# A change to a kernel

A Trainium2 kernel in Tile. Each change is traced through the code before it is run; then its result is given, and at the end why.

## The inputs

From the reference program:

~~~python
D_MODEL = 1024
BATCH = 1
SEQ = 256
DEPTH = 2
HEAD_DIM = 64
A_Q_HEADS = 8
A_KV_HEADS = 2
A_GROUP = A_Q_HEADS // A_KV_HEADS
WINDOW = 128
BLOCK = 128
ROPE_THETA = 500000.0
ROPE_DIM = HEAD_DIM // 4
A_WIDTH = A_Q_HEADS * HEAD_DIM
KV_WIDTH = A_KV_HEADS * HEAD_DIM
B_GROUPS = 8
B_GROUP_DIM = 64
B_WIDTH = B_GROUPS * B_GROUP_DIM
CHUNK = 128
EVEN_IN_WIDTH = A_WIDTH + 2 * KV_WIDTH + 2 * B_WIDTH
EVEN_MIX_WIDTH = A_WIDTH + B_WIDTH
POOL_WINDOWS = (2, 4, 8, 16)
POOL_GROUPS = len(POOL_WINDOWS)
POOL_WIDTH = D_MODEL
POOL_GROUP_DIM = POOL_WIDTH // POOL_GROUPS
MEM_LEN = 256
X_HEADS = 4
X_HEAD_DIM = D_MODEL // X_HEADS
N_EXPERTS = 16
N_EXPERT_GROUPS = 4
EXPERTS_PER_GROUP = N_EXPERTS // N_EXPERT_GROUPS
TOP_K = 2
D_EXPERT = D_MODEL // 2
ALPHA = (2.0 * DEPTH) ** 0.25
BETA = (8.0 * DEPTH) ** -0.25
LN_EPS = 1e-5
GRID_W = 64
CTX_LEN = 256
N_MIXERS = 3
Q_BLOCK = 128
ROPE_BASE = 10000.0
NORM_EPS = 1e-6
DIFF_DH = 64
DIFF_HEADS = D_MODEL // (2 * DIFF_DH)
def setup_inputs(seed=0):
    out = dict(first_inputs(seed))
    for name, value in second_inputs(seed + 1).items():
        if name != "x":
            out[name + "_2"] = value
    return out
def setup_inputs(seed=0):
    import zlib
    import numpy as np
    out = dict(_drawn_inputs(seed))
    spreads = {}
    factors = {'l0_sinks': 8.0,
     'l0_sgu_ln_b': 5.392,
     'ada_b_2': 3.25,
     'norm1_g_2': 8.0,
     'norm2_g_2': 6.848,
     'diff_q_norm_2': 8.0,
     'diff_k_norm_2': 8.0,
     'diff_lambda_q1_2': 64.0,
     'diff_lambda_k1_2': 64.0,
     'diff_lambda_q2_2': 8.0,
     'diff_lambda_k2_2': 8.0,
     'diff_subln_2': 8.0,
     'gqa_q_norm_2': 8.0,
     'gqa_k_norm_2': 8.0}
    for name, (base, spread) in spreads.items():
        noise = np.random.default_rng([zlib.crc32(name.encode()), seed]).standard_normal(out[name].shape)
        drawn = base * np.exp(spread * noise) if base else spread * noise
        out[name] = jnp.asarray(drawn.astype(out[name].dtype))
    for name, factor in factors.items():
        out[name] = (out[name] * factor).astype(out[name].dtype)
    return out
~~~

## The kernel

This version passes the check below. Parts that the changes do not touch are left out, as marked.

~~~python
import math
from contextlib import ExitStack
import numpy as np
import concourse.bass as bass
import concourse.tile as tile
from concourse import mybir
F32 = mybir.dt.float32
F32R = mybir.dt.float32r
I32 = mybir.dt.int32
AF = mybir.ActivationFunctionType
OP = mybir.AluOpType
AX = mybir.AxisListType.X
# ... lines 13 to 17 left out
SLOTS = 64
# ... lines 19 to 26 left out
def _axial(n_tokens, head_dim):
# ... lines 28 to 30 left out
    half = head_dim // 2
# ... lines 32 to 80 left out
        for nh in range(2):
# ... lines 82 to 109 left out
        for s, nm in enumerate("gb"):
# ... lines 111 to 132 left out
        for nm in ("gate", "up"):
# ... lines 134 to 176 left out
def _build(nc, tc, A, out, ctx, order, plan):
    V, S, T, G = nc.vector, nc.scalar, nc.tensor, nc.gpsimd
# ... lines 179 to 181 left out
    def big(shape, dt, nm):
        return bp.tile(shape, dt, tag="big", name=nm, bufs=8)
    def q4(shape, dt, nm):
        return bp.tile(shape, dt, tag="q4", name=nm, bufs=7)
    def s2(shape, dt, nm):
        return bp.tile(shape, dt, tag="s2", name=nm, bufs=8)
    def xt_(nm):
        return bp.tile([128, 1024], F32, tag="x", name=nm, bufs=4)
    def sm(n, nm, dt=F32):
        return sp.tile([128, n], dt, tag="sm" if n <= 8 else "sm2", name=nm, bufs=24 if n <= 8 else 12)
    def mm(shape, nm="mm", tag="A"):
        return pp.tile(shape, F32, tag=tag, name=nm, bufs=3)
    def tp(shape, nm="tp", tag="tp"):
        return pp.tile(shape, F32, tag=tag, name=nm, bufs=2 if tag == "tp" else 3)
# ... lines 196 to 198 left out
    ident = cst[:, C_ID:C_ID + 128]
# ... lines 200 to 202 left out
    def split(hi, lo, src, E=V, H=None):
        (H.tensor_copy if H else S.copy)(hi, src)
        E.tensor_sub(lo, src, hi.bitcast(F32))
# ... lines 206 to 213 left out
    class Stream:
        used, split, loaded, limit, lo, age, whole = 0, 0, 0, 2, (V, V), 0, 2
# ... lines 216 to 275 left out
    W.ready, W.raws, W.held = [], [], []
    def mm3(ps, sh, sl, mh, ml, start, stop_):
        T.matmul(ps, sh, mh, start=start, stop=False)
        T.matmul(ps, sh, ml, start=False, stop=False)
        T.matmul(ps, sl, mh, start=False, stop=stop_)
    def rsqrt(v, n, nm, V=V):
# ... lines 282 to 297 left out
    def tm_half(pss, ts_, xh, xl, halves, k0, nk, width=512):
# ... lines 299 to 306 left out
        pss = [mm([128, 512], f"{name}{t}", tag) for t in range(T_)]
# ... lines 308 to 315 left out
        ps = mm([128, 2, 256], nm)
# ... lines 317 to 362 left out
    def add_ln(idx, x_old, wname, xh, xl, nm, before, between, after, mid=None):
        gb = ln_gb(idx, nm)
        tt = big([128, 2, 1024], F32, nm + "tt")
        st = [sm(16, nm + "st") for _ in range(2)]
        pss, hs = ln_first(tt, st, x_old, wname, xh, xl, mid)
# ... lines 368 to 380 left out
    def ln_acc(tt, st, x_old, t, nh, ps, mid=None):
# ... lines 382 to 386 left out
    def ln_first(tt, st, x_old, wname, xh, xl, mid=None):
        pss = tm_w(wname, (0, 1), xh, xl, mid=mid)
        for t in range(2):
            ln_acc(tt, st, x_old, t, 0, pss[t])
        pss = [mm([128, 512], f"{wname}n{t}", "B") for t in range(2)]
# ... lines 392 to 394 left out
    def add_ln_router(l, x_old, wname, xh, xl, nm):
        gb = ln_gb(3 * l + 1, nm)
        tt = big([128, 2, 1024], F32, nm + "tt")
        st = [sm(16, nm + "st") for _ in range(2)]
        pss, hs = ln_first(tt, st, x_old, wname, xh, xl)
        zh, zl = big([128, 2, 1024], F32R, "zh"), big([128, 2, 1024], F32R, "zl")
# ... lines 401 to 403 left out
        def turn(t, kq):
            p = ps_T[t, kq] = tp([128, 4, 128])
            for i in range(4):
                k = 4 * kq + i
                T.transpose(p[:, i], tt[:, t, k * 128:(k + 1) * 128], ident)
        def turned(t, kq):
            split(th[:, 4 * kq:4 * kq + 4, t * 128:t * 128 + 128], tl[:, 4 * kq:4 * kq + 4, t * 128:t * 128 + 128],
                  ps_T.pop((t, kq)))
        def logits(t):
            for i, s in enumerate((th, tl)):
# ... lines 414 to 416 left out
        def unit(t):
# ... lines 418 to 420 left out
            S.copy(zh[:, t], tt[:, t])
        def rest():
            unit(1)
            for t in range(2):
                G.tensor_sub(zl[:, t], tt[:, t], zh[:, t].bitcast(F32))
            for t in range(2):
                for i, op in enumerate((OP.mult, OP.add)):
                    G.tensor_tensor(tt[:, t], tt[:, t], gb[:, i], op=op)
        ps_T = {}
        S.activation(gb, gb, AF.Copy, scale=ALPHA)
# ... lines 431 to 435 left out
        stats.append(ln_moments(nm, st[0]))
# ... lines 437 to 444 left out
        pl = mm([128, 2, 32], "logit", "B")
# ... lines 446 to 448 left out
        stats.append(ln_moments(nm, st[1]))
# ... lines 450 to 454 left out
        for t, (m, r) in enumerate(stats):
# ... lines 456 to 458 left out
        return tt, zh, zl, lg, rest
# ... lines 460 to 464 left out
    def ada_half(l, j, r, tag):
        w = W.get(f"ada{l}", 2 * j + r, True)
        if r == 0:
            ada_rows.append(mm([128, 512], "ada", tag))
        ps = ada_rows[0]
# ... lines 470 to 475 left out
        row = s2([128, 512], F32, "adar")
        S.copy(row, ps)
        def finish():
            p = mm([128, 4, 128], "adat", tag)
            for b in range(4):
                T.transpose(p[:, b], row[:, b * 128:b * 128 + 128], ident)
# ... lines 482 to 490 left out
        ada_ends.append(finish)
    def ada_gain(l, half):
        a = ada[l][:, 3 * half + 1]
        g = prm[:, (P_N1, P_N2)[half] + 8 * l:(P_N1, P_N2)[half] + 8 * l + 8]
        for c in range(2):
            V.scalar_tensor_tensor(a[:, c], a[:, c], 1.0, g, op0=OP.add, op1=OP.mult)
    def ada_gate(l, half, tag):
        p = mm([128, 128], "gT", tag)
        T.transpose(p[:16], ada[l][:, 3 * half + 2].rearrange("p x k -> p (x k)"), ident)
        gr = s2([128, 128], F32, "gr")
        V.tensor_copy(gr[:16], p[:16])
        G.dma_start(gscr[l][half], gr[:16])
    def gate_row(l, i, c):
        g = q4([128, 1024], F32, "gate") if i == 0 else big([128, 2, 1024], F32, "gate")[:, 0]
# ... lines 505 to 509 left out
    def ada_go(n=1, tag="A"):
# ... lines 511 to 521 left out
    def load_mem(E=V, H=None):
        h, l = big([128, 8, 256], F32R, "memTh"), big([128, 8, 256], F32R, "memTl")
        raw = W.get("memT", 0, True)
        for q in range(4):
            src = raw[q // 2][:, 512 * (q % 2):512 * (q % 2) + 512].rearrange("p (k c) -> p k c", k=2)
            split(h[:, 2 * q:2 * q + 2], l[:, 2 * q:2 * q + 2], src, E, H)
# ... lines 528 to 533 left out
    else:
        W.used = W.split = W.loaded = 1
# ... lines 536 to 539 left out
        for q in range(4):
            c = slice(512 * q, 512 * q + 512)
            nc.sync.dma_start(rx[:, c], A["xT"][:, c])
            nc.sync.dma_start(rwk[:, c], A["w_in0"][0][:, c])
        for q in range(4):
            d, c = (slice(None), slice(2 * q, 2 * q + 2)), slice(512 * (q % 2), 512 * (q % 2) + 512)
            split(xh[d], xl[d], rxv[d])
            hi, lo = wkv[q // 2]
            split(hi[:, c], lo[:, c], rwk[:, 512 * q:512 * q + 512])
    pkv = [mm([128, 256], f"pkv{t}", "B") for t in range(2)]
    tm_half(pkv, (0, 1), fmt(xh), fmt(xl), wkv, 0, 8, 256)
    W.load(2)
    nc.sync.dma_start(posi, A["pos"])
    nc.sync.dma_start(cst, A["cst"])
# ... lines 554 to 567 left out
    V.tensor_tensor(rc, rc, ang, op=OP.max)
# ... lines 569 to 571 left out
    V0 = s2([128, 2, 256], F32, "V0")
    qks = []
    for t in range(2):
        V0v = V0[:, t].rearrange("p (h d e) -> p h d e", h=2, d=2)
        vsrc = pkv[t][:, 128:].rearrange("p (h e) -> p h e", h=2)
        for d in range(2):
            S.copy(V0v[:, :, d], vsrc)
        qk = q4([128, 12, 64], F32, "qk")
        V.tensor_copy(qk[:, 8:10], pkv[t][:, :128].rearrange("p (h e) -> p h e", h=2))
        qks.append(qk)
    pq = tm_w("w_in0", (1, 2), fmt(xh), fmt(xl))
    msk = q4([128, 1024], F32, "msk")[:, :M_N]
    nc.sync.dma_start(msk, A["msk"])
    nc.sync.dma_start(prm, A["prm"])
    nc.sync.dma_start(rows, A["rows"][:, :R_LAM].to_broadcast([128, R_LAM]))
    kds = []
    for t in range(2):
        qk = qks[t]
        S.copy(qk[:, :8].rearrange("p h e -> p (h e)"), pq[t])
        cb = rc[:, 8 * t:8 * t + 8][:, None, :].to_broadcast([128, 10, 8])
        sb = rs[:, 8 * t:8 * t + 8][:, None, :].to_broadcast([128, 10, 8])
        ra, rb = s2([128, 10, 2, 8], F32, "ra"), s2([128, 10, 2, 8], F32, "rb")
# ... lines 594 to 598 left out
        kd = s2([128, 2, 2, 64], F32, "kd")
        for d in range(2):
            V.tensor_copy(kd[:, :, d], qk[:, 8:10])
        kds.append(kd)
    ug = q4([128, 2, 8, 64], F32, "ug")
    pbu = tm_w("w_in0", (3, 4), fmt(xh), fmt(xl))
    wg = q4([128, 8, 128], F32, "wg")
    nc.sync.dma_start(wg, A["sguwT"].rearrange("p (g t) -> p g t", g=8))
    rw = s2([128, 128], F32, "rwraw")
    nc.sync.dma_start(rw, A["router"])
    qkT = big([128, 6, 256], F32, "qkT")
    for t in range(2):
        for half in range(2):
            n = 4 if half == 0 else 2
            p = tp([128, 4, 128])
            for i in range(n):
                src = qks[t][:, 2 * i:2 * i + 2].rearrange("p h e -> p (h e)") if half == 0 else \
                    kds[t][:, i].rearrange("p d e -> p (d e)")
                T.transpose(p[:, i], src, ident)
            S.copy(qkT[:, 4 * half:4 * half + n, t * 128:(t + 1) * 128], p[:, :n])
# ... lines 619 to 622 left out
    for t in range(2):
        W_ = (1 + t) * 128
        Sc = big([128, 8, 256], F32, "Sc")
        for hp in range(4):
            ps = mm([128, 2, 256], "sc", "B")
            h0 = 4 * (hp // 2) + hp % 2
            b = slice((hp % 2) * 64, (hp % 2) * 64 + 64)
# ... lines 630 to 638 left out
        V.tensor_tensor(m, m, sink, op=OP.max)
# ... lines 640 to 644 left out
        Scs.append(Sc)
        dens.append((den, es))
# ... lines 647 to 652 left out
    vt = q4([128, 2, 8, 64], F32, "vt")
    trio = cp.tile([128, 2, 128], F32R, name="trio")
    S.copy(trio, msk[:, M_TRI:M_TRI + 256].rearrange("p (a b) -> p a b", a=2))
    rwhl, rwgb, raff = [], [], []
    for l in range(2):
        hl, gb = cp.tile([128, 8, 32], F32R, name=f"rwhl{l}"), s2([128, 8, 32], F32, "rwgb")
# ... lines 659 to 662 left out
        split(hl[:, :, :16], hl[:, :, 16:], gb[:, :, :16], G, G)
        rwhl.append(hl)
        rwgb.append(gb)
    def router_affine():
        for l in range(2):
            ps = mm([128, 32], "raff", "B")
# ... lines 669 to 673 left out
            raff.append(r)
# ... lines 675 to 683 left out
    def mem_k(l, j, kT):
        ps = fm_chunk(f"xk{l}", j, memh, meml, "memk")
        S.copy(kT[:, 2 * j:2 * j + 2], ps)
    def mem_v(l, nh, vm):
        pss = [mm([128, 512], f"memv{t}") for t in range(2)]
        for i in range(2):
# ... lines 690 to 692 left out
            if i == 1:
                for t in range(2):
                    S.copy(vm[:, t, nh * 512:nh * 512 + 512], pss[t])
# ... lines 696 to 703 left out
    vg = q4([128, 8, 2, 64], F32, "vg")
    units = [(0, 0, 0), (0, 1, 0), (1, 0, 0), (1, 0, 1), (1, 1, 0), (1, 1, 1)]
    PTs, po0 = {}, {}
    def turn0(u):
        t, kh, kc = units[u]
        p = tp([128, 4, 128])
        for i in range(4):
            T.transpose(p[:, i], Scs[t][:, kh * 4 + i, kc * 128:(kc + 1) * 128], ident)
        PTs[u] = s2([128, 4, 128], F32, "PT0")
        S.copy(PTs[u], p)
    def values0(u):
        t, kh, kc = units[u]
        if kc == 0:
            po0[t, kh] = mm([128, 4, 128], "a0", "B")
        po = po0[t, kh]
        T.matmul(po, V0[:, kc, kh * 128:(kh + 1) * 128], PTs[u], start=kc == 0, stop=kc == t)
        if kc == t:
            for o in range(2):
                b = slice(o * 64, o * 64 + 64)
                d = (b, slice(2 * kh, 2 * kh + 2), slice(t * 128, t * 128 + 128))
                split(mh[d], ml[d], po[b, o::2])
    def gate_norm():
# ... lines 726 to 729 left out
        V.tensor_reduce(mu, vf, axis=AX, op=OP.add)
        V.tensor_scalar_mul(mu, mu, 1.0 / 64)
        V.tensor_tensor(vf, vf, bc(mu), op=OP.subtract)
        sq = q4([128, 16, 64], F32, "sq")
        S.activation(sq, vf, AF.Square)
        yield
        V.tensor_reduce(var, sq, axis=AX, op=OP.add)
        V.tensor_scalar(var, var, 1.0 / 64, LN_EPS, op0=OP.mult, op1=OP.add)
        r = rsqrt(var, 16, "sgr")
        V.tensor_tensor(vf, vf, bc(r), op=OP.mult)
        yield
        V.tensor_tensor(vt, vt, gb(0), op=OP.mult)
# ... lines 742 to 749 left out
    sg_gb = q4([128, 2, 512], F32, "sggb")
    nc.sync.dma_start(sg_gb, A["sguln"].to_broadcast([128, 1024]).rearrange("p (a b) -> p a b", a=2))
# ... lines 752 to 758 left out
    for t in range(2):
        nc.sync.dma_start(x[t], A["x"][t])
# ... lines 761 to 769 left out
    pmx = [mm([128, 4, 2, 64], "pmx", "B") for _ in range(2)]
# ... lines 771 to 773 left out
    for t in range(2):
        for q in range(2):
            u = ug[:, t, 4 * q:4 * q + 4]
            tmp = s2([128, 4, 64], F32, "gtmp")
# ... lines 778 to 780 left out
    def gate_T():
        for t in range(2):
            p = tp([128, 4, 128])
            uf = ug[:, t].rearrange("p g c -> p (g c)")
            for i in range(4):
                T.transpose(p[:, i], uf[:, i * 128:(i + 1) * 128], ident)
            d = (slice(None), slice(4, 8), slice(t * 128, t * 128 + 128))
            split(mh[d], ml[d], p)
    V.memset(csil, 0.0)
    S.activation(csil[:, :, :2], prm[:, P_C:P_C + 16].rearrange("p (k c) -> p k c", c=2), AF.Silu)
    def cross(l, x, xh, xl, kT, vm, mid):
        qT = big([128, 8, 256], F32, "xqT")
        for j in range(4):
            ps = fm_chunk(f"xq{l}", j, xh, xl, "xq")
            S.copy(qT[:, 2 * j:2 * j + 2], ps)
# ... lines 796 to 799 left out
        for t in range(2):
            ts_ = slice(t * 128, t * 128 + 128)
            mx, sums = sm(4, "xmx"), sm(4, "xsum")
            for hp in range(2):
                ps = mm([128, 2, 256], "xs", "B")
# ... lines 805 to 810 left out
                P = Ps[t, hp] = s2([128, 2, 256], F32, "xP")
# ... lines 812 to 820 left out
        for t in range(2):
            ts_ = slice(t * 128, t * 128 + 128)
            for hp in range(2):
                p = tp([128, 2, 2, 128])
                for mc in range(2):
                    for i in range(2):
                        T.transpose(p[:, mc, i], Ps[t, hp][:, i, mc * 128:mc * 128 + 128], ident)
                for mc in range(2):
                    (S.copy if mc else V.tensor_copy)(PT[:, mc, 2 * hp:2 * hp + 2, ts_], p[:, mc])
        W.ahead()
        oh, ol = big([128, 8, 256], F32R, "xoh"), big([128, 8, 256], F32R, "xol")
        for h in range(4):
            ps = mm([128, 2, 256], "xo", "B")
# ... lines 834 to 837 left out
            split(oh[:, 2 * h:2 * h + 2], ol[:, 2 * h:2 * h + 2], ps)
        return add_ln_router(l, x, f"xo{l}", fmt(oh), fmt(ol), f"ln2_{l}")
    def exp_exact(e, d, n):
        kf, r, p, sc = (sm(n, "ex" + c) for c in "krps")
        V.tensor_scalar(kf, d, 1.44269504088896341, 12582912.0, op0=OP.mult, op1=OP.add)
# ... lines 843 to 848 left out
        V.tensor_scalar(sc.bitcast(I32), kf, 127.0, 8388608.0, op0=OP.add, op1=OP.mult)
        V.scalar_tensor_tensor(e, p, 1.0, sc, op0=OP.add, op1=OP.mult)
    def gather(l, k, ps, zh, zl, P, dst):
        ks = slice(k * 128, k * 128 + 128)
        for i, z in enumerate((zh, zl)):
            for t in range(2):
                T.matmul(ps, z[:, t, ks], P[:, t], start=i + t == 0, stop=i + t == 2)
        c = P_LN + 16 * (3 * l + 1) + k
        S.activation(dst, ps, AF.Identity, scale=prm[:, c:c + 1], bias=prm[:, c + 8:c + 9])
    def route(l, x):
        tt, zh, zl, lg, rest = x
# ... lines 860 to 866 left out
        V.tensor_reduce(mx, r3(lg), axis=AX, op=OP.max)
# ... lines 868 to 872 left out
        V.tensor_reduce(den, r3(e), axis=AX, op=OP.add)
        V.reciprocal(den, den)
        V.tensor_tensor(r3(sc), r3(e), b16(den), op=OP.mult)
        V.tensor_tensor(r3(bi), r3(sc), rows[:, None, R_BIAS:R_BIAS + 16].to_broadcast([128, 2, 16]), op=OP.add)
        ada_go(2)
        gt, eq = s2([128, 8, 4, 4], F32, "rgt"), s2([128, 8, 4, 4], F32, "req")
# ... lines 879 to 881 left out
        V.tensor_tensor(gt, b_o, b_s, op=OP.is_gt)
        V.tensor_tensor(eq, b_o, b_s, op=OP.is_equal)
        V.tensor_tensor(eq, eq, tri4, op=OP.mult)
        V.tensor_tensor(gt, gt, eq, op=OP.add)
        rank, sel, bs, gs = sm(32, "rank"), sm(32, "sel"), sm(32, "bs"), sm(8, "gs")
        V.tensor_reduce(g4(rank), gt, axis=AX, op=OP.add)
        V.tensor_scalar(sel, rank, 2.0, None, op0=OP.is_lt)
        V.tensor_tensor(bs, bi, sel, op=OP.mult)
        V.tensor_reduce(gs, g4(bs), axis=AX, op=OP.add)
        gm, ge, gsel = sm(2, "gm"), sm(8, "ge"), sm(8, "gsel", F32R)
        gs2, ge2, gsel2 = (a.rearrange("p (t g) -> p t g", t=2) for a in (gs, ge, gsel))
        b4 = lambda a: a[:, :, None].to_broadcast([128, 2, 4])
        V.tensor_reduce(gm, gs2, axis=AX, op=OP.max)
        for t in range(2):
            V.scalar_tensor_tensor(ge2[:, t], gs2[:, t], gm[:, t:t + 1], cst[:, C_DESC:C_DESC + 4],
                                   op0=OP.is_equal, op1=OP.mult)
        V.tensor_reduce(gm, ge2, axis=AX, op=OP.max)
        V.tensor_tensor(gsel2, ge2, b4(gm), op=OP.is_equal)
        W.limit = 0
        esel = sm(32, "esel", F32R)
        V.tensor_tensor(g4(esel), g4(sel), gsel.bitcast(F32)[:, :, None].to_broadcast([128, 8, 4]), op=OP.mult)
        pos = mm([128, 32], "pos", "B")
        tri, one = trio[:, 0], trio[:, 1]
        T.matmul(pos[:, :16], tri, esel[:, :16], start=True, stop=True)
        T.matmul(pos[:, 16:], one, esel[:, :16], start=True, stop=False)
        T.matmul(pos[:, 16:], tri, esel[:, 16:], start=False, stop=True)
        tot = mm([128, 16], "tot", "A")
        for t in range(2):
            T.matmul(tot, one, esel[:, 16 * t:16 * t + 16], start=t == 0, stop=t == 1)
        eself = esel.bitcast(F32)
        ofi, ofint = sm(1, "ofi"), cp.tile([128, 1], I32, name=f"ofint{l}")
        V.tensor_reduce(ofi, tot, axis=AX, op=OP.max)
        V.tensor_scalar(ofint, ofi, SLOTS + 0.5, None, op0=OP.is_gt)
        pm = sm(32, "posm")
        V.scalar_tensor_tensor(pm, pos, 1.0, eself, op0=OP.add, op1=OP.mult)
        ada_end()
        Pm = [q4([128, 2, 512], F32R, "Pm") for _ in range(2)]
        for h in range(2):
            for t in range(2):
                e0 = 16 * t + 8 * h
                V.tensor_tensor(Pm[h][:, t].rearrange("p (e s) -> p e s", e=8),
                                iota[:, None, :SLOTS].to_broadcast([128, 8, SLOTS]),
                                pm[:, e0:e0 + 8][:, :, None].to_broadcast([128, 8, SLOTS]), op=OP.is_equal)
        def weights():
            comb, cd = sm(32, "comb"), sm(2, "cd")
            V.tensor_tensor(comb, sc, eself, op=OP.mult)
            V.tensor_reduce(cd, r3(comb), axis=AX, op=OP.add)
# ... lines 929 to 934 stand in the diff
            for k in ks:
                gather(l, k, mm([128, 512], "gat", tags[k % 2]), zh, zl, Pm[h], xg[h][k // 4][:, k % 4])
        W.limit = 2
        W.load(len(order))
        gather_half(0, range(8))
        return xg, gather_half, Pm, comb, tt
    def hidden_T(hm):
        p = tp([128, 4, 128])
        for i in range(4):
            T.transpose(p[:, i], hm[:, i * 128:(i + 1) * 128], ident)
        hT = s2([128, 4, 128], F32, "hT")
        S.copy(hT, p)
        return hT
    def gated(pg, pu, cgc):
        sg, hm = s2([128, 512], F32, "sg"), s2([128, 512], F32, "hm")
        S.activation(sg, pg, AF.Silu)
        V.scalar_tensor_tensor(hm, pu, cgc, sg, op0=OP.mult, op1=OP.mult)
        return hm
    def out_split(po):
        oh, ol = q4([128, 1024], F32R, "oh"), q4([128, 1024], F32R, "ol")
        for nh in range(2):
            c = slice(nh * 512, nh * 512 + 512)
            split(oh[:, c], ol[:, c], po[nh])
        return oh, ol
    def scatter(oh, ol, lhs, tt, t, tags=("tp", "B")):
        for nh in range(2):
            c = slice(nh * 512, nh * 512 + 512)
            ps = tp([128, 512], "sct", tags[nh])
            T.matmul(ps, lhs, oh[:, c], start=True, stop=False)
            T.matmul(ps, lhs, ol[:, c], start=False, stop=True)
            V.tensor_add(tt[:, t, c], tt[:, t, c], ps)
    def overflow(l, ofint, pm, weights, tt, zh, zl):
        if plan:
            return
# ... lines 969 to 1027 stand in the diff
        hm, hT, o = {}, {}, {}
        def first(p, nm):
            ps = mm([128, 512], "p" + nm[0])
            h, b = divmod(p, 4)
            for c in range(4):
                w = W.get(f"{nm}{l}", (p, c), True)
                for kk in range(2):
                    k = 2 * c + kk
                    for s in range(2):
                        T.matmul(ps[64 * s:64 * s + 64], xg[h][k // 4][:, k % 4, 128 * b + 64 * s:128 * b + 64 * s + 64],
                                 w[s][:, kk * 512:kk * 512 + 512], start=k == 0, stop=k == 7)
                W.load(len(order))
            return ps
        def down(p, hT):
            po = [mm([128, 512], f"po{nh}", "B") for nh in range(2)]
            for k in range(4):
                w = W.get(f"down{l}", (p, k), True)
                for nh in range(2):
                    for s in range(2):
                        T.matmul(po[nh][64 * s:64 * s + 64], hT[:, k, 64 * s:64 * s + 64],
                                 w[s][:, nh * 512:nh * 512 + 512], start=k == 0, stop=k == 3)
                W.load(len(order))
            return out_split(po)
        def back(p, t, *tags):
            scatter(*o[p], PT[p // 4][:, p % 4, t], tt, t, *tags)
        W.spare.update(big=1)
        for p in range(9):
            if p == 4:
                W.spare["big"] = 3
            if p == 8:
                W.spare.update(w=0, big=0, x=1 - l, q=1 - l)
                W.lo = V, G
            if p < 8:
                pg = first(p, "gate")
            if p == 0:
                gather_half(1, range(4), "BB")
                pc = mm([128, 128], "pc", "B")
                for q in range(8):
                    for t in range(2):
                        T.matmul(pc[:, 16 * q:16 * q + 16], Pm[q // 4][:, t, 128 * (q % 4):128 * (q % 4) + 128].bitcast(F32),
                                 comb[:, 16 * t:16 * t + 16], start=t == 0, stop=t == 1)
                cg = cp.tile([128, 8], F32, name=f"cg{l}")
                for s in range(2):
                    V.tensor_copy(cg[64 * s:64 * s + 64], pc[64 * s:64 * s + 64, s:s + 127:18])
            else:
                hT[p - 1] = hidden_T(hm.pop(p - 1))
            if p > 1:
                back(p - 2, 0)
            if p < 8:
                pu = first(p, "up")
                hm[p] = gated(pg, pu, cg[:, p:p + 1])
            if p == 0:
                gather_half(1, range(4, 8), "BB")
                for h in range(2):
                    for t in range(2):
                        ps = tp([128, 4, 128])
                        for i in range(4):
                            T.transpose(ps[:, i], Pm[h][:, t, i * 128:i * 128 + 128].bitcast(F32), ident)
                        S.copy(PT[h][:, :, t], ps)
# ... lines 1087 to 1090 left out
            if p:
                o[p - 1] = down(p - 1, hT.pop(p - 1))
# ... lines 1093 to 1110 left out
    last, tt = moe(0, x, {8: lambda: next(mk)})
# ... lines 1112 to 1128 left out
    G.dma_start(band.rearrange("p a b c -> p (a b c)"), A["band"].bitcast(F32R))
    invc = q4([128, 4, 256], F32, "invc")
    G.dma_start(invc, A["invc"].rearrange("p (g t) -> p g t", g=4))
    hh, hl = big([128, 2, 1024], F32R, "h1h"), big([128, 2, 1024], F32R, "h1l")
    for nh in range(2):
        pss = tm_w("w_in1", (2 * nh, 2 * nh + 1), fmt(xh), fmt(xl), tag="AB"[nh])
        for t in range(2):
            c = slice(nh * 512, nh * 512 + 512)
            split(hh[:, t, c], hl[:, t, c], pss[t])
# ... lines 1138 to 1141 left out
    def pool_out(g):
        split(ph[:, 2 * g:2 * g + 2], pl_[:, 2 * g:2 * g + 2], pfs[g])
    for g in range(4):
        ps = mm([128, 2, 256], "pool", "AB"[g % 2])
        for i in range(2):
            c = slice((2 * g + i) * 128, (2 * g + i) * 128 + 128)
# ... lines 1148 to 1152 left out
        pf = s2([128, 2, 256], F32, "pf")
        V.tensor_tensor(pf, ps, invc[:, g][:, None, :].to_broadcast([128, 2, 256]), op=OP.mult)
        pfs.append(pf)
# ... lines 1156 to 1163 left out
        ps = mm([128, 2, 256], "mapd")
# ... lines 1165 to 1187 left out
    def lhs_of(hT):
        return tuple((lambda k, t, h=h: h[k // 4][:, k % 4, t * 128:(t + 1) * 128]) for h in hT)
    def square_sum(ss, t, hf=None):
        junk = s2([128, 512], F32, "junk")
        for h in ((0, 1) if hf is None else (hf,)):
            S.activation(junk, xs4[t][:, 512 * h:512 * h + 512], AF.Square, accum_out=ss[:, t, h:h + 1])
    def rms_r(ss, xc, nm, E=V):
# ... lines 1195 to 1198 left out
    def rms_z(ss, xc, nm, E=V):
        r = rms_r(ss, xc, nm, E)
        z = []
        for t in range(2):
            zt = q4([128, 1024], F32, nm + "z")
            E.tensor_scalar_mul(zt, xs4[2 * xc + t], r[:, t:t + 1])
            z.append(zt)
# ... lines 1206 to 1209 left out
    def rms_steps(l, half, xc, hT, z):
        sA, sB = 3 * half + 1, 3 * half
        for kp in range(4):
            p = tp([128, 2, 2, 128])
            for i in range(2):
                for t in range(2):
                    c = (2 * kp + i) * 128
                    T.transpose(p[:, i, t], z[t][:, c:c + 128], ident)
            f = s2([128, 2, 256], F32, "hf")
# ... lines 1219 to 1222 left out
            d = (slice(None), slice(2 * kp % 4, 2 * kp % 4 + 2), slice(256 * xc, 256 * xc + 256))
            V.tensor_copy(hT[0][kp // 2][d], f)
            V.tensor_sub(hT[1][kp // 2][d], f, hT[0][kp // 2][d].bitcast(F32))
            yield
    def rms_tile(l, half, hT, ss, t):
        v, z = sm(1, "rtv"), q4([128, 1024], F32, "rtz")
# ... lines 1229 to 1232 left out
        a = ada[l][:, 3 * half:3 * half + 2, 0]
        for kp in range(4):
            p, f = tp([128, 2, 128]), s2([128, 2, 128], F32, "hf")
            for i in range(2):
                c = (2 * kp + i) * 128
                T.transpose(p[:, i], z[:, c:c + 128], ident)
# ... lines 1239 to 1241 left out
            d = (slice(None), slice(2 * kp % 4, 2 * kp % 4 + 2), slice(t * 128, t * 128 + 128))
            V.tensor_copy(hT[0][kp // 2][d], f)
            V.tensor_sub(hT[1][kp // 2][d], f, hT[0][kp // 2][d].bitcast(F32))
        yield
    def rope_tables(name, dh, off, E=V):
        n = dh // 4
        raw = s2([128, 2, 2, dh], F32, "rtraw")
        G.dma_start(raw.rearrange("p a b c -> p (a b c)"), A[name])
        gains = s2([128, 2, dh], F32, "gains")
        G.dma_start(gains.rearrange("p a b -> p (a b)"), A["rows"][:, off:off + 2 * dh].to_broadcast([128, 2 * dh]))
        yield
        tabs = []
        both = q4([128, 2, 2, 2, 128], F32, "tb") if dh == 128 else None
        for i in range(2):
            tb = bp.tile([128, 2, 2, dh], F32, tag="tb", name="tb", bufs=2) if dh == 64 else both[:, i]
# ... lines 1257 to 1263 left out
            tabs.append(tb)
        yield tabs
    def rotate(qs, nt, nh, t0, dh, tb, E=V):
        n = dh // 4
        sq = s2([128, 512], F32, "rot")[:, :nt * nh * dh].rearrange("p (t h d) -> p t h d", t=nt, h=nh)
# ... lines 1269 to 1276 left out
    def residual(ps, t, nh, gate, ss=None, E=V):
        c = slice(512 * nh, 512 * nh + 512)
        tmp = s2([128, 512], F32, "rtmp")
        V.tensor_tensor(tmp, ps, gate[t // 2][:, c], op=OP.mult)
# ... lines 1281 to 1286 left out
    def lambda_():
        lt, ls = s2([128, 2, 64], F32, "lt"), sm(2, "ls")
        lr = s2([128, 4, 64], F32, "lr4")
        G.dma_start(lr, A["rows"][:, R_LAM:R_LAM + 256].to_broadcast([128, 256]).rearrange("p (a b) -> p a b", b=64))
        V.tensor_tensor(lt, lr[:, 0:2], lr[:, 2:4], op=OP.mult)
        V.tensor_reduce(ls, lt, axis=AX, op=OP.add)
# ... lines 1293 to 1296 left out
    class Quarter:
        def __init__(self, qd):
            self.qd, self.w, self.ps, self.todo = qd, {}, {}, []
            self.T = [[q4([128, 2, 512], F32R, f"d{a}T")] for a in "qk"]
            if qd == 2:
                lo = [wp.tile([128, 1024], F32R, tag=t, name=t, bufs=6) for t in ("wh", "wl")]
            else:
                both = big([128, 2, 1024], F32R, "dlo")
                lo = both[:, 0], both[:, 1]
            for i in range(2):
                self.T[i].append(lo[i].rearrange("p (h t) -> p h t", h=2))
            self.v = q4([128, 4, 256], F32, "dv")
            self.rq, self.ss = sm(16, "drq"), {}
        def half(self, part, xc, t, last):
# ... lines 1311 to 1315 left out
            for i, (hi, lo) in enumerate(self.w[part]):
                for kk in range(4):
                    k, c = 4 * i + kk, slice(kk * 256, kk * 256 + 256)
# ... lines 1319 to 1326 left out
        def end(self, part, xc, ps):
            if part == 2:
                S.copy(self.v[:, 2 * xc:2 * xc + 2], ps)
                return
            qs, sq = s2([128, 2, 4, 64], F32, "qs"), s2([128, 512], F32, "qsq")
            S.copy(qs.rearrange("p t h d -> p t (h d)"), ps)
# ... lines 1333 to 1341 left out
            self.todo.append([0, part, xc, qs, r if part else None])
# ... lines 1343 to 1348 left out
        def turn(self, age=0):
            self.scale(2 * age)
            while self.todo and self.todo[0][0] >= age * (1 + self.todo[0][1]):
                _, part, xc, qs, _ = self.todo.pop(0)
                p = tp([128, 2, 2, 128])
                qf = qs.rearrange("p t (h m) d -> p t h (m d)", h=2)
                for h in range(2):
                    for t in range(2):
                        T.transpose(p[:, h, t], qf[:, t, h], ident)
# ... lines 1358 to 1363 left out
                else:
                    split(hi, lo, p)
    class Unit:
        po, rs, os = {}, {}, []
# ... lines 1368 to 1370 left out
        def scores(self):
# ... lines 1372 to 1375 left out
            pss = [mm([128, 512], "dsc", "B")[:, :n] for _ in range(2)]
            for m, ps in enumerate(pss):
                b = slice(64 * m, 64 * m + 64)
# ... lines 1379 to 1384 left out
            for m in range(2):
                P = s2([128, 512], F32, "dP")
                S.activation(P[:, :n], pss[m], AF.Exp, bias=mx[:, m:m + 1], scale=rq[:, m:m + 1],
                             accum_out=self.sums[:, m:m + 1])
                self.P.append(P)
# ... lines 1390 to 1398 left out
        def turn(self):
            p = tp([128, 4, 128])
            for kc in range(self.nk):
                T.transpose(p[:, kc], self.P[0][:, kc * 128:(kc + 1) * 128], ident)
            S.copy(self.P[1][:, :self.nk * 128], p[:, :self.nk].rearrange("p a b -> p (a b)"))
        def values(self):
            key = self.Q.qd, self.h
            if key not in self.po:
                self.po[key] = mm([128, 4, 128], "po2")
            po = self.po[key]
            for kc in range(self.nk):
                T.matmul(po[:, self.ti], self.P[1][:, kc * 128:(kc + 1) * 128],
                         self.Q.v[:, self.k0 + kc, self.h * 128:self.h * 128 + 128],
                         start=kc == 0, stop=kc == self.nk - 1)
            if self.ti == 1:
                g = self.finish(self.po.pop(key), self.rs.pop(key))
                next(g)
                self.os.append(g)
        def finish(self, po, rs):
            b4 = lambda a: a[:, :, None].to_broadcast([128, 4, 128])
            os_, sq, ss = q4([128, 4, 128], F32, "os"), s2([128, 4, 128], F32, "osq"), sm(4, "oss")
            V.tensor_tensor(os_, po, b4(rs), op=OP.mult)
# ... lines 1421 to 1428 left out
            p = tp([128, 4, 128])
            for t in range(4):
                T.transpose(p[:, t], os_[:, t], ident)
# ... lines 1432 to 1441 left out
    def swiglu(l, xcs, hT, fills, end, hooks={}):
        nt = 2 * len(xcs)
        n = 128 * nt
        tiles = order4[-nt:]
# ... lines 1446 to 1451 left out
        def products(ps, hi, lo, cs):
            for k in range(8):
                c = slice(k * 128, k * 128 + 128)
                h_, l_ = (h[k // 4][:, k % 4, cs] for h in hT)
# ... lines 1456 to 1458 left out
        def chunk(j, first=None):
            w = W.get(f"gu{l}", j)
            pss = [mm([128, 512], "fg"), mm([128, 512], "fu")]
            if first is None:
                for ps, (hi, lo) in zip(pss, w):
                    products(ps, hi, lo, slice(0, n))
            else:
                for ps, (hi, lo) in zip(pss, w):
                    products(ps, hi, lo, slice(256, 512))
                first()
                for ps, (hi, lo) in zip(pss, w):
                    products(ps, hi, lo, slice(0, 256))
            W.ahead()
            sg = s2([128, 512], F32, "fsg")
            S.activation(sg[:, :n], pss[0][:, :n], AF.Silu)
            V.tensor_tensor(sg[:, :n], pss[1][:, :n], sg[:, :n], op=OP.mult)
            hd = hid[j] = q4([128, 2, 512], F32R, "hid")
            split(hd[:, 0, :n], hd[:, 1, :n], sg[:, :n])
        def down_half(ps, t, j, half, i0, i1):
            hi, lo = half
            ts_ = slice(t * 128, t * 128 + 128)
            for i in range(2):
                c = slice(i * 512, i * 512 + 512)
                mm3(ps, hid[j + i][:, 0, ts_], hid[j + i][:, 1, ts_], hi[:, c], lo[:, c],
                    i == 0 and i0, i == 1 and i1)
        chunk(0, fills)
        ada_step()
        chunk(1)
        ada_end()
        gate = {xc: gate_row(l, 1, xc) for xc in xcs}
        k0 = 0
        for b, nk in enumerate(FFN_BLOCKS):
            for j in range(k0 + 1 + (b == 0), k0 + nk + (b < 3)):
                chunk(j)
                if l == 0 and j in (5, 11, 17):
                    ada_go(2, "B")
            if b < 3:
                for nh in range(2):
                    pss = {t: mm([128, 512], "fd", "B" if i < 3 else "A") for i, t in enumerate(tiles)}
# ... lines 1498 to 1502 left out
                    for t in tiles:
                        residual(pss[t], t, nh, gate)
# ... lines 1505 to 1510 left out
        for n, (t, nh) in enumerate(last):
# ... lines 1512 to 1515 left out
            for i, h in enumerate(hs[nh]):
                down_half(ps, t, k0 + 2 * i, h, i == 0, i == nk // 2 - 1)
            end(ps, t, nh, gate)
    hT = Lh = Ll = None
    Qs, oTs = [], {}
    def context_rows():
        W.spare["x"] = 1
        lambda_()
        for t in range(2):
            xs4[2 + t] = xt_(f"c{t}")
            G.dma_start(xs4[2 + t], A["ctx"][t])
    def context_start():
        nonlocal hT, Lh, Ll, tabs
# ... lines 1529 to 1538 left out
        hT = hT_tiles("h0")
        Lh, Ll = lhs_of(hT)
        rms_T(0, 0, 1, hT, z)
        Qs.append(Quarter(0))
        W.lo = G, G
        gb5.append(ln_gb(5, "ln3_1"))
# ... lines 1545 to 1547 left out
    last, tt = moe(1, x, {1: context_rows, **{p: lambda: next(cs) for p in (4, 5, 6, 8)}})
# ... lines 1549 to 1576 left out
        S.activation(zx[t], xs4[t], AF.Square, accum_out=ss[:, t:t + 1])
# ... lines 1578 to 1638 left out
        ps = mm([128, 512], "dout")
# ... lines 1640 to 1653 left out
    gate = [gate_row(0, 0, c) for c in range(2)]
# ... lines 1655 to 1665 left out
    hT = None
    pss = {}
    for i, t in enumerate(order4):
        for nh, (hi, lo) in enumerate(hs):
# ... lines 1670 to 1677 left out
    hT = hT_tiles("f0")
# ... lines 1679 to 1702 left out
    def context_T():
# ... lines 1704 to 1708 left out
        hT = hT2
# ... lines 1710 to 1736 left out
        ps = mm([128, 512], "gkv", "B")
# ... lines 1738 to 1770 left out
    gate = [gate_row(1, 0, 0)]
# ... lines 1772 to 1811 left out
    def g_scores(u):
        kv, t, hq = u // 8, u // 4 % 2, u % 4
        ps = mm([128, 512], "gsc", "B")
# ... lines 1815 to 1817 left out
        V.tensor_reduce(m, ps, axis=AX, op=OP.max)
        V.scalar_tensor_tensor(m, m, -1.0, r, op0=OP.mult, op1=OP.mult)
        P = s2([128, 512], F32, "gP")
        S.activation(P, ps, AF.Exp, bias=m, scale=r, accum_out=s)
# ... lines 1822 to 1826 left out
    def g_turn(u):
# ... lines 1828 to 1830 left out
        P, _ = Pg.pop(u)
# ... lines 1832 to 1835 left out
    def g_values(b):
        kv, t = divmod(b, 2)
        po = mm([128, 4, 128], "gpo")
# ... lines 1839 to 1867 left out
    pss = [mm([128, 512], "gout") for _ in range(2)]
# ... lines 1869 to 1876 left out
    hT = hT_tiles("f1")
    rT = [rms_tile(1, 1, hT, ss, t) for t in range(2)]
    for t in range(2):
        ps = mm([128, 512], "gout", "B")
# ... lines 1881 to 1893 left out
def kernel(**inputs):
# ... lines 1895 to 1898 left out
    A = {n: nc.dram_tensor(n, a.shape, mybir.dt.from_np(a.dtype), kind="ExternalInput").ap()
# ... lines 1900 to 1905 left out
~~~

## The check

Each version is built for the chip and then run in the instruction-level simulator with its race detector on. The run must end, and the outputs must be finite and agree with the reference within bounds. A version can fail by a data race, a semaphore race, a deadlock, NaN or inf, wrong values, a read of memory that it has not written, or a refusal by the build. The simulator fills memory that was never written with NaN and refuses most reads of bytes that still belong to an earlier tile. Tile gives a tile its slot at its first write; tiles of one tag take their slots in the order in which the code first writes them, while other ready work may be reordered; a deadlock over slots is found when the kernel is built. The race detector takes semaphore waits and drains, with what follows from them, as order. Queue order serves between TensorE's matmuls and transposes, except in the row-tile case below; on another engine it does not order a compute instruction's write after an earlier compute instruction's read, whatever the distance. It also counts as data races, when nothing orders them, two engines on one PSUM bank and 32-partition quadrant, reads included; two matmuls from different row tiles of one tiling mode into one bank and quadrant; and two Pool instructions in which different Q7 cores both read or both write the same 16 partitions, the cores being counted from each operand's start partition. A wait on an engine's compute instruction covers its earlier compute instructions. Most reads of SBUF or PSUM bytes last written under another tensor's name are refused, padding included.

## Change 1, to the kernel above

~~~diff
--- before.py
+++ after.py
@@ -929,6 +929,7 @@
             V.reciprocal(cd, cd)
             V.tensor_tensor(r3(comb), r3(comb), b16(cd), op=OP.mult)
             return comb
+        overflow(l, ofint, pm, weights, tt, zh, zl)
         comb = weights()
         xg = [[big([128, 4, 512], F32, "xg") for _ in range(2)] for _ in range(2)]
         def gather_half(h, ks, tags="AB"):
@@ -969,59 +970,62 @@
         v0 = nc.values_load(ofint[:1, 0:1], min_val=0, max_val=1)
         with tc.If(v0 > 0):
             comb = weights()
-            both = s2([128, 16, 4], F32, "both")
+            both, P2, PT2 = s2([128, 16, 4], F32, "both"), s2([128, 2, 128], F32R, "P2"), s2([128, 2, 128], F32R, "PT2")
+            x2, o2, h2 = big([128, 2, 1024], F32, "x2"), big([128, 2, 1024], F32R, "o2"), big([128, 3, 512], F32, "h2")
+            ps = [mm([128, 512], "pg"), mm([128, 512], "pu")] + [mm([128, 512], f"po{nh}", "B") for nh in range(2)]
+            p = tp([128, 4, 128])
+            ps_, px, cg2 = sm(2, "ps"), sm(8, "px"), sm(1, "cg2")
             for i, s in enumerate((pm, comb)):
                 V.tensor_copy(both[:, :, 2 * i:2 * i + 2], s.rearrange("p (t e) -> p e t", t=2))
             G.dma_start(lists[l].rearrange("a p c -> p a c"), both.rearrange("p (a s) c -> p a (s c)", s=2))
             with tc.For_i(0, 8, 1) as pair:
-                px = sm(8, "px")
                 nc.sync.dma_start(px, lists[l][bass.ds(pair, 1)].rearrange("a p c -> (a p) c"))
                 for s in range(2):
                     for r in range(2):
-                        beyond(l, pair, s, px[:, 4 * s:4 * s + 4], SLOTS + 128 * r, tt, zh, zl)
-    def beyond(l, pair, half, px, first, tt, zh, zl):
-        ps_, P2 = sm(2, "ps"), s2([128, 2, 128], F32R, "P2")
+                        beyond(l, pair, s, px[:, 4 * s:4 * s + 4], SLOTS + 128 * r, tt, zh, zl,
+                               P2, PT2, x2, o2, h2, ps, p, ps_, cg2)
+    def beyond(l, pair, half, px, first, tt, zh, zl, P2, PT2, x2, o2, h2, ps, p, ps_, cg2):
         V.tensor_scalar_add(ps_, px[:, :2], -float(first))
         for t in range(2):
             V.tensor_scalar(P2[:, t], iota, ps_[:, t:t + 1], None, op0=OP.is_equal)
-        x2 = q4([128, 8, 128], F32, "x2")
+        f2 = x2[:, 0].rearrange("p (k n) -> p k n", k=8)
         for k in range(8):
-            gather(l, k, mm([128, 512], "gat", "B")[:, :128], zh, zl, P2, x2[:, k])
-        pc2 = mm([128, 4], "pc2", "B")
+            gather(l, k, ps[2 + k % 2][:, :128], zh, zl, P2, f2[:, k])
         for t in range(2):
-            T.matmul(pc2[:, :1], P2[:, t].bitcast(F32), px[:, 2 + t:3 + t], start=t == 0, stop=t == 1)
-        cg2 = sm(1, "cg2")
-        V.tensor_copy(cg2, pc2[:, :1])
-        p = tp([128, 4, 128])
+            T.matmul(ps[2][:, :1], P2[:, t].bitcast(F32), px[:, 2 + t:3 + t], start=t == 0, stop=t == 1)
+        V.tensor_copy(cg2, ps[2][:, :1])
         for t in range(2):
             T.transpose(p[:, t], P2[:, t].bitcast(F32), ident)
-        PT2 = s2([128, 2, 128], F32R, "PT2")
         S.copy(PT2, p[:, :2])
+        w = x2[:, 1]
         def chunk(nm, c):
-            d = raw2[c % 2]
-            nc.sync.dma_start(d, A[f"{nm}{l}"][bass.ds(pair, 1), c, :, 1024 * half:1024 * half + 1024]
+            nc.sync.dma_start(w, A[f"{nm}{l}"][bass.ds(pair, 1), c, :, 1024 * half:1024 * half + 1024]
                               .rearrange("a p n -> (a p) n"))
-            return d
-        both = big([128, 2, 1024], F32, "raw2")
-        raw2 = both[:, 0], both[:, 1]
-        pss = []
-        for nm in ("gate", "up"):
-            ps = mm([128, 512], "p" + nm[0])
+        for i, nm in enumerate(("gate", "up")):
             for c in range(4):
-                w = chunk(nm, c)
+                chunk(nm, c)
                 for kk in range(2):
                     k = 2 * c + kk
-                    T.matmul(ps, x2[:, k], w[:, kk * 512:kk * 512 + 512], start=k == 0, stop=k == 7)
-            pss.append(ps)
-        hT = hidden_T(gated(*pss, cg2))
-        po = [mm([128, 512], f"po{nh}", "B") for nh in range(2)]
+                    T.matmul(ps[i], f2[:, k], w[:, kk * 512:kk * 512 + 512], start=k == 0, stop=k == 7)
+        sg, hm, hT = (h2[:, i] for i in range(3))
+        S.activation(sg, ps[0], AF.Silu)
+        V.scalar_tensor_tensor(hm, ps[1], cg2, sg, op0=OP.mult, op1=OP.mult)
+        for i in range(4):
+            T.transpose(p[:, i], hm[:, i * 128:(i + 1) * 128], ident)
+        S.copy(hT.rearrange("p (k n) -> p k n", k=4), p)
         for k in range(4):
-            w = chunk("down", k)
+            chunk("down", k)
             for nh in range(2):
-                T.matmul(po[nh], hT[:, k], w[:, nh * 512:nh * 512 + 512], start=k == 0, stop=k == 3)
-        oh, ol = out_split(po)
+                T.matmul(ps[2 + nh], hT[:, 128 * k:128 * k + 128], w[:, nh * 512:nh * 512 + 512], start=k == 0, stop=k == 3)
+        for nh in range(2):
+            c = slice(nh * 512, nh * 512 + 512)
+            split(o2[:, 0, c], o2[:, 1, c], ps[2 + nh])
         for t in range(2):
-            scatter(oh, ol, PT2[:, t], tt, t)
+            for nh in range(2):
+                c = slice(nh * 512, nh * 512 + 512)
+                for i in range(2):
+                    T.matmul(ps[nh], PT2[:, t], o2[:, i, c], start=i == 0, stop=i == 1)
+                V.tensor_add(tt[:, t, c], tt[:, t, c], ps[nh])
     def moe(l, x, hooks):
         xg, gather_half, Pm, comb, tt = route(l, x)
         PT = [q4([128, 4, 2, 128], F32R, "PmT") for _ in range(2)]
~~~

### Trace

1. Hunks in order.
 - `route`: adds `overflow(l, ofint, pm, weights, tt, zh, zl)` before `comb = weights()`.
 - `overflow`: tiles are now named before the loop. These are three s2 (`both`, `P2`, `PT2`), three big (`x2`, `o2`, `h2`), two A banks, two B banks, one tp bank, and sm `ps_`, `px`, `cg2`.
 - - `beyond` signature: receives all of them but `both`.
 - Gather: into `f2 = x2[:, 0]`, through `ps[2 + k % 2][:, :128]`.
 - Gate column: through `ps[2][:, :1]`. `PT2` comes through `p`.
 - `chunk`: one buffer, `w = x2[:, 1]`, instead of two.
 - Gate/up: into `ps[0]`, `ps[1]`. `sg`, `hm`, `hT` are thirds of `h2`.
 - Down: into `ps[2]`, `ps[3]`, split into `o2`. The scatter is written out through `ps[nh]`.

2. Was there an earlier call, so that tokens are now counted twice? `overflow` needs `ofint`, `pm` and `weights`. `moe` receives only `xg, gather_half, Pm, comb, tt`, and no printed line of `route` after `pm` calls it; the text from `ada_end()` to `return xg, ...` is complete with the diff. So the routine was not called from there before, and the call is new. There is no double addition.

3. Is every argument defined at the call? `ofint` is written by `V.tensor_scalar(ofint, ofi, SLOTS + 0.5, None, op0=OP.is_gt)`. `pm` is written before `ada_end()`. `weights` closes over `sc`, `eself` and `r3`, all set earlier. `tt`, `zh`, `zl` come from `x`. With `plan` set the function returns at once. It never calls `W.get`, so the order recorded by the plan pass and the order of the real pass agree.

4. Is the branch taken in the run? `ofint` is 1 when some expert total exceeds 64.5. The average is 256*2/16 = 32. The version before had 64 slots per expert and no second path, so a 65th token would have lost an expert output, and the check passed. So `v0` is most likely 0 on both layers. The body must then build and schedule, and the data path around it must hold when it is skipped. The body is still traced below as if taken.

5. Big slots, 8 of 8 KiB. `x2` is 2*1024*4 = 8192 bytes, `o2` the same, `h2` 3*512*4 = 6144 bytes, so the slot size does not grow. Later, in `moe`, four `xg` are live with `tt`, `zh`, `zl`: 7, and `W.spare.update(big=1)` stands there too. At the call none of the four `xg` is written, so 3 + 3 = 6. Could `gb` of the norm still be held? It is read by `rest()`, whose call is in left-out lines; even held, the count is 7. A held `th` or `tl` pair would exceed it, but their last printed use is in the router logits, which precede `lg`. The count closes on the printed lines.

6. s2 slots, 8 of 2 KiB. `both` is 16*4*4 = 256 bytes, `P2` and `PT2` 1024 each. `gt` and `eq` end at the rank reduction, so three are needed. The q4 pool is no longer used in the body. sm adds `ps_`, `px`, `cg2` and `cd` to 24 slots, and sm2 adds a `comb` to 12 alongside `sc`, `pm`, `esel`. None reaches its limit from visible holders.

7. PSUM: tag A needs two of 3, B two of 3, tp one of 2. `pos` (B) is last read by the write of `pm`, and `tot` (A) by `ofi`. `ada_go(2)` followed by `ada_end()` closes the ada row; if one A bank stayed held, two would be free. The five tiles fit at once, and because `beyond` takes no further ones, nothing rotates inside the loop.

8. First writes: `px`, `ps_`, `P2`, `x2`, `ps` are named outside `For_i` but first written inside it. Does a trip read one before writing it? The DMA writes `px`, then `V.tensor_scalar_add(ps_, ...)`, then `P2`, then the gathers and `f2`. Each is written before it is read in pair 0, pair 4 and pair 7, and none is read after the loop. How the builder places the release of such a tile cannot be read from these lines.

9. Gather trips: k=0 uses `ps[2]`, k=1 `ps[3]`, k=2 `ps[2]` again, after ScalarE has read k=0. These are accesses to the same tile, so Tile puts a wait there. Each k starts a group with `start=i + t == 0` and closes at i=t=1. `f2[:, k]` is [128,128] and k=7 ends at column 1024 of `x2[:, 0]`, short of `w`. Then `ps[2][:, :1]` gets a fresh start, is copied to `cg2`, and the down group opens it with another start.

10. The single weight buffer: c=0 is loaded, two matmuls read it, c=1 overwrites it. Is there a race with a matmul still reading? Both accesses are on tile `x2`, so a semaphore orders the DMA after the matmuls; only overlap is lost. The down chunks also use [128,1024], which matches `w[:, nh * 512:...]`.

11. `h2`: Silu writes part 0. VectorE writes part 1 from `ps[1]`, scalar `cg2` and `sg`, with one PSUM tensor input, which is legal as the Trainium skill's PSUM page allows one. Four transposes fill `p`, 512 fp32, exactly one bank, and part 2 receives it. `hT[:, 128 * k:128 * k + 128]` is hidden chunk k, as `hidden_T` gave.

12. Scatter: `PT2` and `o2` are both F32R, written by ScalarE copies or VectorE subtraction through `split`. For t=0, nh=0, i=0 starts and i=1 stops, then VectorE adds to `tt[:, 0, :512]`. At t=1 `ps[0]` restarts after that read, ordered as accesses to one tile. `ps[0]` as gate product was read by Silu long before.

13. Layout of the list: `both[:, e, 0:2]` holds positions, `2:4` weights. One pair is 8 columns, and half s takes `4*s`. `px[:, :2]` minus 64 or 192 against `iota` of 128 columns covers positions 64..319, beyond the 256 possible. The signs and ranges fit.

14. `tt` on the skipped path: nothing written only inside the If is read outside, since `comb = weights()` runs again after it. On the taken path `tt` must already carry gain and bias; `rest` is called in left-out lines, before `pm`. Addition commutes with the later `back`.

15. Prefetched weight DMAs may be in flight at the If; Tile generates all semaphores at block edges, and no manual one is added. `values_load` reads `ofint`, a persistent tile written by VectorE, also tracked.

16. Weighing: no certain fault is found. The riskiest new access is the set of slots needed inside the conditional block, `x2, o2, h2` above all. It closes on `xg = [[big(...)...]]`, which needs four such slots later, with the same tiles live. What remains is a slot cycle or a builder objection around the block, neither shown by the printed lines. The forecast is a pass.

Verdict before the run: it passes the check (chance of passing: 66 in 100).

### Result

The version passed the check. It also gave the right result on a Trainium2 chip.

## Why change 1 passed

A near version deadlocked:

~~~text
DeadlockException: Deadlock detected!
Tile x2_2216 (needed by I-2186, BassTileConditionalBlock from kernel.py::971) is waiting for a slot of tag 'q4' of pool 'big' (bufs=7); only 4 of that tag's slots are held (by Pm_2166, Pm_2167, spare_2118, spare_2119), but this control-flow block can't start until as many are free as its body uses.
If the tiles on a line above must be live at the same time, raise bufs= for their tag or give some of them another tag.
  line 1903, in kernel: with tile.TileContext(nc) as tc:
~~~

From that version to this one:

~~~diff
--- before.py
+++ after.py
@@ -971,57 +971,60 @@
         with tc.If(v0 > 0):
             comb = weights()
-            both = s2([128, 16, 4], F32, "both")
+            both, P2, PT2 = s2([128, 16, 4], F32, "both"), s2([128, 2, 128], F32R, "P2"), s2([128, 2, 128], F32R, "PT2")
+            x2, o2, h2 = big([128, 2, 1024], F32, "x2"), big([128, 2, 1024], F32R, "o2"), big([128, 3, 512], F32, "h2")
+            ps = [mm([128, 512], "pg"), mm([128, 512], "pu")] + [mm([128, 512], f"po{nh}", "B") for nh in range(2)]
+            p = tp([128, 4, 128])
+            ps_, px, cg2 = sm(2, "ps"), sm(8, "px"), sm(1, "cg2")
             for i, s in enumerate((pm, comb)):
                 V.tensor_copy(both[:, :, 2 * i:2 * i + 2], s.rearrange("p (t e) -> p e t", t=2))
             G.dma_start(lists[l].rearrange("a p c -> p a c"), both.rearrange("p (a s) c -> p a (s c)", s=2))
             with tc.For_i(0, 8, 1) as pair:
-                px = sm(8, "px")
                 nc.sync.dma_start(px, lists[l][bass.ds(pair, 1)].rearrange("a p c -> (a p) c"))
                 for s in range(2):
                     for r in range(2):
-                        beyond(l, pair, s, px[:, 4 * s:4 * s + 4], SLOTS + 128 * r, tt, zh, zl)
-    def beyond(l, pair, half, px, first, tt, zh, zl):
-        ps_, P2 = sm(2, "ps"), s2([128, 2, 128], F32R, "P2")
+                        beyond(l, pair, s, px[:, 4 * s:4 * s + 4], SLOTS + 128 * r, tt, zh, zl,
+                               P2, PT2, x2, o2, h2, ps, p, ps_, cg2)
+    def beyond(l, pair, half, px, first, tt, zh, zl, P2, PT2, x2, o2, h2, ps, p, ps_, cg2):
         V.tensor_scalar_add(ps_, px[:, :2], -float(first))
         for t in range(2):
             V.tensor_scalar(P2[:, t], iota, ps_[:, t:t + 1], None, op0=OP.is_equal)
-        x2 = q4([128, 8, 128], F32, "x2")
+        f2 = x2[:, 0].rearrange("p (k n) -> p k n", k=8)
         for k in range(8):
-            gather(l, k, mm([128, 512], "gat", "B")[:, :128], zh, zl, P2, x2[:, k])
-        pc2 = mm([128, 4], "pc2", "B")
+            gather(l, k, ps[2 + k % 2][:, :128], zh, zl, P2, f2[:, k])
         for t in range(2):
-            T.matmul(pc2[:, :1], P2[:, t].bitcast(F32), px[:, 2 + t:3 + t], start=t == 0, stop=t == 1)
-        cg2 = sm(1, "cg2")
-        V.tensor_copy(cg2, pc2[:, :1])
-        p = tp([128, 4, 128])
+            T.matmul(ps[2][:, :1], P2[:, t].bitcast(F32), px[:, 2 + t:3 + t], start=t == 0, stop=t == 1)
+        V.tensor_copy(cg2, ps[2][:, :1])
         for t in range(2):
             T.transpose(p[:, t], P2[:, t].bitcast(F32), ident)
-        PT2 = s2([128, 2, 128], F32R, "PT2")
         S.copy(PT2, p[:, :2])
+        w = x2[:, 1]
         def chunk(nm, c):
-            d = raw2[c % 2]
-            nc.sync.dma_start(d, A[f"{nm}{l}"][bass.ds(pair, 1), c, :, 1024 * half:1024 * half + 1024]
+            nc.sync.dma_start(w, A[f"{nm}{l}"][bass.ds(pair, 1), c, :, 1024 * half:1024 * half + 1024]
                               .rearrange("a p n -> (a p) n"))
-            return d
-        both = big([128, 2, 1024], F32, "raw2")
-        raw2 = both[:, 0], both[:, 1]
-        pss = []
-        for nm in ("gate", "up"):
-            ps = mm([128, 512], "p" + nm[0])
+        for i, nm in enumerate(("gate", "up")):
             for c in range(4):
-                w = chunk(nm, c)
+                chunk(nm, c)
                 for kk in range(2):
                     k = 2 * c + kk
-                    T.matmul(ps, x2[:, k], w[:, kk * 512:kk * 512 + 512], start=k == 0, stop=k == 7)
-            pss.append(ps)
-        hT = hidden_T(gated(*pss, cg2))
-        po = [mm([128, 512], f"po{nh}", "B") for nh in range(2)]
+                    T.matmul(ps[i], f2[:, k], w[:, kk * 512:kk * 512 + 512], start=k == 0, stop=k == 7)
+        sg, hm, hT = (h2[:, i] for i in range(3))
+        S.activation(sg, ps[0], AF.Silu)
+        V.scalar_tensor_tensor(hm, ps[1], cg2, sg, op0=OP.mult, op1=OP.mult)
+        for i in range(4):
+            T.transpose(p[:, i], hm[:, i * 128:(i + 1) * 128], ident)
+        S.copy(hT.rearrange("p (k n) -> p k n", k=4), p)
         for k in range(4):
-            w = chunk("down", k)
+            chunk("down", k)
             for nh in range(2):
-                T.matmul(po[nh], hT[:, k], w[:, nh * 512:nh * 512 + 512], start=k == 0, stop=k == 3)
-        oh, ol = out_split(po)
+                T.matmul(ps[2 + nh], hT[:, 128 * k:128 * k + 128], w[:, nh * 512:nh * 512 + 512], start=k == 0, stop=k == 3)
+        for nh in range(2):
+            c = slice(nh * 512, nh * 512 + 512)
+            split(o2[:, 0, c], o2[:, 1, c], ps[2 + nh])
         for t in range(2):
-            scatter(oh, ol, PT2[:, t], tt, t)
+            for nh in range(2):
+                c = slice(nh * 512, nh * 512 + 512)
+                for i in range(2):
+                    T.matmul(ps[nh], PT2[:, t], o2[:, i, c], start=i == 0, stop=i == 1)
+                V.tensor_add(tt[:, t, c], tt[:, t, c], ps[nh])
     def moe(l, x, hooks):
         xg, gather_half, Pm, comb, tt = route(l, x)
~~~

The version holds because the conditional block asks for few slots and none of tag `q4`. The near version's body took `x2 = q4([128, 8, 128], F32, "x2")` and, through `out_split`, `oh` and `ol` from `q4`: three per `beyond`, twelve over its four unrolled calls. The message says the block "can't start until as many are free as its body uses". Four of seven were held, by two `Pm` and two `spare` tiles, leaving three. The exact count charged is not printed, but by the message it was more than the three that were free. Both `Pm` are read only after the block, so that wait could not end.

The lines that prevent it are `x2, o2, h2 = big(...), big(...), big(...)`, named once before `For_i` and passed into `beyond`. They need three of eight `big` slots, while `tt`, `zh`, `zl` hold three. `f2` and `w` are halves of `x2`, and `o2` replaces `oh`, `ol`. The block also takes two banks of tag A, two of B and one of `tp`, and three `s2` tiles, with no new tile per call. Scatter goes through `ps[nh]`. Reuse of one tile is ordered by Tile's tracked dependencies. The rule comes from the message, the slot demands from the code.

The trace in hindsight. The forecast was right. Steps 5 to 7 decided it, and step 6 noted that `q4` leaves the body while two `Pm` live. It missed the two `Pm` and two `spare` tiles and the rule that the whole block waits for its slots. Step 13's "positions 64..319" holds only for positions counted from 0. `pm` adds 1 and is zero for unselected tokens, so `iota`, which is not printed, likely starts at 1, and in the values of `pm` the two ranges are then 65..192 and 193..320. The conclusion stands. Step 4's untaken branch is an inference, step 5's freed `gb`, `th`, `tl` and step 7's ada bank rest on left-out lines, and step 14's placing of `rest` does too. The pass settles the slot and builder doubts of steps 8 and 16. It does not show that the body ran with `v0` above 0.

To carry over. When a call to a Tile conditional block is added, a cautious check is to count per tag the tiles its whole body uses that hold no slot yet, unrolled calls and helpers included, against the slots free at its start, counting out tiles read only after the block and prefetch spares.
